# A change to a kernel

A Trainium2 kernel in raw Bass. Each change is traced through the code before it is run; then its result is given, and at the end why.

## The inputs

From the reference program:

~~~python
D_MODEL = 1024
BATCH = 1
SEQ = 256
DEPTH = 1
CHUNK = 64
D_MIX = D_MODEL
GM_GROUPS = 8
GM_GROUP_DIM = 64
GM_WIDTH = GM_GROUPS * GM_GROUP_DIM
GM_BLOCK = 128
DN_HEADS = 4
DN_HEAD_DIM = 128
DN_WIDTH = DN_HEADS * DN_HEAD_DIM
DN_CONV = 4
D_IN = 2 * GM_WIDTH + 4 * DN_WIDTH + 2 * DN_HEADS
D_FF = 2816
EPS = 1e-6
MEM_LEN = 256
FFN_RES_WEIGHT = 0.5
CONV_A_WIDTH = D_MODEL
CONV_A_K = 3
SSM_D_INNER = 2 * D_MODEL
SSM_HEAD_DIM = 64
SSM_HEADS = SSM_D_INNER // SSM_HEAD_DIM
SSM_GROUPS = 4
SSM_STATE = 128
SSM_CONV_K = 4
SSM_CHUNK = 128
SSM_CONV_CH = SSM_D_INNER + 2 * SSM_GROUPS * SSM_STATE
XATTN_HEADS = 4
XATTN_HEAD_DIM = D_MODEL // XATTN_HEADS
XATTN_SCALE = 1.0 / math.sqrt(XATTN_HEAD_DIM)
IN_SIZES = (CONV_A_WIDTH, CONV_A_WIDTH, CONV_A_WIDTH,
            SSM_D_INNER, SSM_CONV_CH, SSM_HEADS,
            D_MODEL, D_MODEL)
D_IN_PROJ = sum(IN_SIZES)
IN_SPLITS = tuple(int(v) for v in np.cumsum(IN_SIZES)[:-1])
_drawn_inputs = setup_inputs
def setup_inputs(seed=0):
    out = dict(first_inputs(seed))
    for name, value in second_inputs(seed + 1).items():
        if name != "x":
            out[name + "_2"] = value
    return out
def setup_inputs(seed=0):
    import zlib
    import numpy as np
    out = dict(_drawn_inputs(seed))
    spreads = {}
    factors = {'gm_ln_g': 2.677,
     'gm_ln_b': 6.944,
     'ffn1_norm_2': 5.396,
     'mix_norm_2': 2.768,
     'ssm_conv_b_2': 4.702,
     'ssm_d_2': 64.0,
     'ssm_norm_2': 19.15,
     'xattn_norm_2': 8.0,
     'mem_norm_2': 8.0,
     'ffn2_norm_2': 21.521,
     'final_norm_2': 7.933}
    for name, (base, spread) in spreads.items():
        noise = np.random.default_rng([zlib.crc32(name.encode()), seed]).standard_normal(out[name].shape)
        drawn = base * np.exp(spread * noise) if base else spread * noise
        out[name] = __import__('jax').numpy.asarray(drawn.astype(out[name].dtype))
    for name, factor in factors.items():
        out[name] = (out[name] * factor).astype(out[name].dtype)
    return out
~~~

## The kernel

This version passes the check below. Parts that the changes do not touch are left out, as marked.

~~~python
from contextlib import ExitStack
import numpy as np
import concourse.bass as bass
from concourse import mybir
F32 = mybir.dt.float32
F32R = mybir.dt.float32r
BF16 = mybir.dt.bfloat16
ALU = mybir.AluOpType
ACT = mybir.ActivationFunctionType
P = 128
T = 256
NT = T // P
D = 1024
KD = D // P
DFF = 2816
KFF = DFF // P
CH = 256
NCH = DFF // CH
RING = 4
SLOT = 2048
EPS = 1e-6
GM_G, GM_C, GM_W = 8, 64, 512
H1, DH1 = 4, 128
TAPS1 = 4
CONV_A_K = 3
SSM_IN, SSM_HD, SSM_H, SSM_G, SSM_N = 2048, 64, 32, 4, 128
# ... lines 27 to 32 stand in the diff
        self.name, self.granules, self.g, self.n = name, granules, g, 512
def plan_stream():
    units, count = {}, [0]
    full = [(0, 1, 2, 3), (4, 5, 6, 7)]
    def add(name, granules=full):
        units[name] = Unit(name, granules, count[0])
        count[0] += len(granules)
# ... lines 40 to 42 left out
        for half in range(2):
# ... lines 44 to 56 left out
    for half in range(2):
        add(f"m2.os{half}.0")
        add(f"m2.os{half}.1", [(8, 9, 10, 11), (12, 13, 14, 15)])
    first, second = [(0, 1, 2, 3)] * 2, [(4, 5, 6, 7)] * 2
# ... lines 61 to 68 left out
B_FFN0, B_MIX1, B_FFN1, B_FFN2, B_MIX2, B_XA, B_FFN3, B_OUT = range(8)
FFN_NORM = (B_FFN0, B_FFN1, B_FFN2, B_FFN3)
# ... lines 71 to 77 left out
def build(nc, w, out, row_scratch):
    units = plan_stream()
# ... lines 80 to 83 left out
        at = place[0]
# ... lines 85 to 88 left out
    ones = sb("ones", [P, P])
    gain = sb("gain", [P, 7, KD])
    dn_gain = sb("dn_gain", [P, 1])
    ss = sb("ss", [P, NT, 2])
    ssg = sb("ssg", [P, NT, 2])
    ms = sb("ms", [P, NT])
    msg = sb("msg", [P, NT])
    rstd = sb("rstd", [P, NT])
    rstd_final = sb("rstd_final", [P, NT])
    rstd_both = sb("rstd_both", [P, NT])
    minus_half = sb("minus_half", [P, NT * H1])
# ... lines 100 to 123 left out
    raw = sb("raw", [P, RING, SLOT])
    whi = sb("whi", [P, RING, SLOT], F32R)
    wlo = sb("wlo", [P, RING, SLOT], F32R)
    x = sb("x", [P, NT, D])
    xT = sb("xT", [P, KD, 2, T], F32R)
    xT_hi, xT_lo = xT[:, :, 0, :], xT[:, :, 1, :]
    scratch = place[0]
    CELL = 4096
    def cell(name, n, shape, dt=F32, plus=0):
        return nc.alloc_sbuf_tensor_at(name, shape, dt, offset=scratch + n * CELL + plus)
    hid_hi = cell("hid_hi", 0, [P, KFF, T], F32R)
# ... lines 135 to 140 stand in the diff
    acc = nc.alloc_psum_tensor("acc", [P, 4, 512], F32)
    work = nc.alloc_psum_tensor("work", [P, 4, 512], F32)
    def sem(name):
        return ctx.enter_context(nc.semaphore(name))
    x_loaded = [sem("x0_loaded"), sem("x1_loaded")]
    ident_loaded, params_loaded = sem("ident_loaded"), sem("params_loaded")
    raw_ready = [sem(f"raw_ready{s}") for s in range(RING)]
    hi_ready = sem("hi_ready")
    lo_even, lo_odd = sem("lo_even"), sem("lo_odd")
    gran_done = sem("gran_done")
    resid_done = sem("resid_done")
    xt_done = sem("xt_done")
    xhi_done, xlo_done = sem("xhi_done"), sem("xlo_done")
    sq_done, squares = sem("sq_done"), sem("squares")
    pool_chain = sem("pool_chain")
    rstd_ready = sem("rstd_ready")
    half_const = sem("half_const")
    silu_done, h_done = sem("silu_done"), sem("h_done")
    hidt_done, hidhi_done, hidlo_done = sem("hidt_done"), sem("hidhi_done"), sem("hidlo_done")
    final1_loaded = sem("final1_loaded")
    final_gained, gained_squared, x_rescaled = sem("final_gained"), sem("gained_squared"), sem("x_rescaled")
    out_stored = sem("out_stored")
    S = Signals(nc, ctx)
    block = ctx.enter_context(nc.Block())
# ... lines 165 to 171 stand in the diff
        kts = u.granules[i]
        return buf[:, (u.g + i) % RING, 0:len(kts) * u.n].rearrange("p (k n) -> p k n", n=u.n)
    def pair(q):
        return [acc[:, 2 * q + t, :] for t in range(NT)]
    def load(sp, u, i, tile, it=None):
        g = u.g + i
        if g >= RING:
# ... lines 179 to 198 stand in the diff
        if g >= RING:
            wait(act, gran_done, g - RING + 1, it, RING)
# ... lines 201 to 236 stand in the diff
        for k in range(4):
            for t in range(NT):
                bank = work[:, 2 * half + k // 2, :]
                at = (k % 2) * T + t * P
                c = half * 512 + k * P
                tr = pe.transpose(bank[:, at:at + P], x[:, t, c:c + P], ident[:, :])
        tr.then_inc(xt_done, 1)
    def xt_tile(half, k):
        return work[:, 2 * half + k // 2, (k % 2) * T:(k % 2 + 1) * T]
    squared = [0]
    def square(act, src, total):
        if squared[0]:
            act.wait_ge(squares, squared[0])
        act.activation(junk[:, 0:src.shape[-1]], src, ACT.Square, accum_out=total).then_inc(squares, 1)
        squared[0] += 1
    def square_x(act, b, half):
        if b:
            act.wait_ge(resid_done, 2 * (b - 1) + half + 1)
            act.wait_ge(rstd_ready, b)
        else:
            act.wait_ge(x_loaded[half], 16)
        for t in range(NT):
            square(act, x[:, t, half * 512:(half + 1) * 512], ss[:, t, half:half + 1])
# ... lines 260 to 266 stand in the diff
                           scale=gain[:, b, kt:kt + 1]).then_inc(xhi_done, 1)
    def rest_xt(dve, b, half):
        for k in range(4):
            kt = 4 * half + k
            if k % 2 == 0:
                dve.wait_ge(xhi_done, 8 * b + kt + 2)
            st = dve.scalar_tensor_tensor(out=xT_lo[:, kt, :], in0=xt_tile(half, k),
                                          scalar=gain[:, b, kt:kt + 1],
                                          in1=xT_hi[:, kt, :].bitcast(F32), op0=ALU.mult, op1=ALU.subtract)
        st.then_inc(xlo_done, 1)
    def residual(dve, b, half, u, banks, alpha):
        residual_half(dve, b, half, u.g + len(u.granules), banks, alpha)
    def residual_half(dve, b, half, granules, banks, alpha):
        dve.wait_ge(gran_done, granules)
        if b == B_MIX2:
            dve.wait_ge(x_rescaled, NT)
        dve.wait_ge(sq_done, 2 * b)
# ... lines 284 to 287 left out
        st.then_inc(resid_done, 1)
    def apply_final1(dve, half):
        c = slice(half * 512, (half + 1) * 512)
        dve.wait_ge(final1_loaded, 16)
        dve.wait_ge(sq_done, 2 * B_FFN2 + half + 1)
# ... lines 293 to 295 left out
    def square_gained(act, half):
        act.wait_ge(final_gained, half + 1)
        for t in range(NT):
            square(act, x[:, t, half * 512:(half + 1) * 512], ssg[:, t, half:half + 1])
# ... lines 300 to 306 stand in the diff
    def link(pool, op):
        op.then_inc(pool_chain, 1)
        chained[0] += 1
        pool.wait_ge(pool_chain, chained[0])
    def reciprocal_rms(pool, b):
        pool.wait_ge(sq_done, 2 * b + 2)
        link(pool, pool.tensor_tensor(ms[:, :], ss[:, :, 0], ss[:, :, 1], ALU.add))
        link(pool, pool.tensor_scalar(ms[:, :], ms[:, :], 1.0 / D, EPS, ALU.mult, ALU.add))
        if b != B_FFN2:
            pool.tensor_tensor(rstd[:, :], ms[:, :], minus_half[:, 0:NT], ALU.pow).then_inc(rstd_ready, 1)
            return
        link(pool, pool.tensor_tensor(rstd_final[:, :], ms[:, :], minus_half[:, 0:NT], ALU.pow))
        pool.wait_ge(gained_squared, 2)
        link(pool, pool.tensor_tensor(msg[:, :], ssg[:, :, 0], ssg[:, :, 1], ALU.add))
        link(pool, pool.tensor_tensor(msg[:, :], msg[:, :], rstd_final[:, :], ALU.mult))
        link(pool, pool.tensor_tensor(msg[:, :], msg[:, :], rstd_final[:, :], ALU.mult))
        link(pool, pool.tensor_scalar(msg[:, :], msg[:, :], 1.0 / D, EPS, ALU.mult, ALU.add))
        link(pool, pool.tensor_tensor(rstd_both[:, :], msg[:, :], minus_half[:, 0:NT], ALU.pow))
        pool.tensor_tensor(rstd[:, :], rstd_both[:, :], rstd_final[:, :], ALU.mult).then_inc(rstd_ready, 1)
    TURNS = 3
    def ffn_loads(sp, f):
        up_tiles, down_tiles = w[f"t_ffn{f}_up"], w[f"t_ffn{f}_down"]
# ... lines 329 to 343 stand in the diff
        up(10)
        for half in range(2):
            for j in range(3):
                for i in range(2):
                    load(sp, units[f"ffn{f}.down{half}.{j}"], i, down_tiles[half])
    ffn_off = (0, 1, 0, 1)
    def ffn_banks(f, c):
        return pair((c + ffn_off[f]) % 2)
    def ffn_hidden_t(pe, f, c, it=None):
        n = NCH * f + c
        wait(pe, h_done, 2 * (n + 1), it, 4)
        if n >= 2:
            wait(pe, hidlo_done, n - 1, it, 2)
        bank = work[:, c % 2, :]
        for kt in range(2):
# ... lines 359 to 362 left out
    def ffn_tensor(pe, f):
        b = FFN_NORM[f]
        def up(c, it=None, halfway=None, after_k=None):
            n = NCH * f + c
            u = units[f"ffn{f}.up{c}"]
            if c >= 2:
                wait(pe, h_done, 2 * (n - 1), it, 4)
            multiply(pe, u, 0, xT_hi, xT_lo, ffn_banks(f, c), True, False, it, after_k)
# ... lines 371 to 380 stand in the diff
            up(3, it, halfway=lambda: ffn_hidden_t(pe, f, 2, it))
            up(4, it, halfway=lambda: ffn_hidden_t(pe, f, 3, it))
        up(9, halfway=lambda: ffn_hidden_t(pe, f, 8))
        up(10, halfway=lambda: ffn_hidden_t(pe, f, 9))
        for half in range(2):
            banks = ffn_banks(f, NCH + half)
            if half == 0:
                pe.wait_ge(h_done, 2 * (NCH * f + 10))
            else:
                pe.wait_ge(h_done, 2 * (NCH * f + 11))
            for j in range(3):
                u = units[f"ffn{f}.down{half}.{j}"]
                if j == 2:
                    pe.wait_ge(hidlo_done, NCH * f + 11)
                elif half == 0 and j == 0:
                    pe.wait_ge(hidlo_done, NCH * f + 10)
                multiply(pe, u, 0, hid_hi, hid_lo, banks, j == 0, False)
                if half == 0 and j == 0:
# ... lines 399 to 405 stand in the diff
            n = NCH * f + c
            wait_unit_done(act, units[f"ffn{f}.up{c}"], it)
            if n:
                wait(act, h_done, 2 * n, it, 4)
            for t in range(NT):
                act.activation(gate_act[:, t, :], ffn_banks(f, c)[t][:, 0:CH], ACT.Silu,
                               scale=rstd[:, t:t + 1]).then_inc(silu_done, 1)
        def round_hidden(c, it=None):
            n = NCH * f + c
            wait(act, hidt_done, n + 1, it, 2)
            at = slice(2 * c, 2 * c + 2) if it is None else bass.ds(it * 4 + 2 * c, 2)
            act.activation(hid_hi[:, at, :].rearrange("p k t -> p (k t)"), work[:, c % 2, :],
                           ACT.Copy).then_inc(hidhi_done, 1)
        def step(c, it=None):
            silu(c - 1, it)
# ... lines 421 to 434 stand in the diff
        step(1)
        step(2)
        with act.Fori(0, TURNS) as it:
# ... lines 438 to 440 left out
        down = [units[f"ffn{f}.down{half}.{j}"] for half in range(2) for j in range(3)] + next_units
# ... lines 442 to 452 left out
        square_x(act, b + 1, 0)
        if b + 1 == B_FFN2:
            square_gained(act, 0)
        split_hi(act, down[4], 0)
        if b + 1 != B_OUT:
            round_xt(act, b + 1, 0)
        split_hi(act, down[4], 1)
# ... lines 460 to 466 stand in the diff
            n = NCH * f + c
            if n >= 2:
                wait(dve, hidt_done, n - 1, it, 2)
            for t in range(NT):
                wait(dve, silu_done, 2 * n + t + 1, it, 4)
                dve.scalar_tensor_tensor(out=hidden[:, c % 2, t, :], in0=ffn_banks(f, c)[t][:, CH:2 * CH],
                                         scalar=rstd[:, t:t + 1], in1=gate_act[:, t, :],
                                         op0=ALU.mult, op1=ALU.mult).then_inc(h_done, 1)
        def rest_hidden(c, it=None):
            n = NCH * f + c
            wait(dve, hidhi_done, n + 1, it, 2)
            at = slice(2 * c, 2 * c + 2) if it is None else bass.ds(it * 4 + 2 * c, 2)
            flat = "p k t -> p (k t)"
            dve.tensor_tensor(hid_lo[:, at, :].rearrange(flat), work[:, c % 2, :],
                              hid_hi[:, at, :].rearrange(flat).bitcast(F32), ALU.subtract).then_inc(hidlo_done, 1)
        def step(c, it=None):
# ... lines 483 to 489 stand in the diff
        with dve.Fori(0, TURNS) as it:
            step(3, it)
            step(4, it)
        step(9)
        down = [units[f"ffn{f}.down{half}.{j}"] for half in range(2) for j in range(3)] + next_units
        product(9)
        split_lo(dve, down[0], 0)
# ... lines 497 to 501 left out
        split_lo(dve, down[3], 0)
        residual(dve, b + 1, 0, down[2], ffn_banks(f, NCH), 0.5)
        if b + 1 == B_FFN2:
            apply_final1(dve, 0)
        split_lo(dve, down[4], 0)
        if b + 1 != B_OUT:
# ... lines 508 to 520 stand in the diff
            step(3, it)
            step(4, it)
        step(9)
        for half in range(2):
            for j in range(3):
# ... lines 526 to 532 stand in the diff
    ya_hi = cell("ya_hi", 2, [P, 4, T], F32R)
    k_tok = cell("k_tok", 3, [P, NT, 512])
# ... lines 535 to 596 left out
    def dlink(op):
        op.then_inc(S["dve_chain"], 1)
        dve_count[0] += 1
        return dve_count[0]
    def dwait(dve, n=None):
        dve.wait_ge(S["dve_chain"], dve_count[0] if n is None else n)
    act_count = [0]
    def alink(op):
        op.then_inc(S["act_chain"], 1)
        act_count[0] += 1
    def await_own(act):
        act.wait_ge(S["act_chain"], act_count[0])
# ... lines 609 to 637 left out
    def conv(dve, n, dst, taps, weight):
        last = [0] * 4
        for s in range(1, taps):
            for blk in range(4):
                if s == 1 and blk % 2 == 0:
                    dve.wait_ge(S["tap_ready"], 4 * convs["dve"] + blk + 2)
                if s > 1:
                    dwait(dve, last[blk])
# ... lines 646 to 656 left out
    def narrow_product(pe, both, n):
        for kt in range(KD):
            mm = pe.matmul(work[0:2 * n, 3, :], both[:, kt, :, :].rearrange("p a n -> p (a n)"),
                           xT[:, kt, :, :].rearrange("p a t -> p (a t)"), start=kt == 0, stop=kt == KD - 1)
        mm.then_inc(S["narrow_product"], 1)
    def narrow_copy(act, n, count):
        act.wait_ge(S["narrow_product"], count)
        act.activation(narrow_sum[0:2 * n, :], work[0:2 * n, 3, :], ACT.Copy).then_inc(S["narrow_copied"], 1)
    def narrow_tokens(pe, n, count, pick, dst):
        pe.wait_ge(S["narrow_copied"], count)
        for t in range(NT):
            for part in range(2):
                c = part * T + t * P
                mm = pe.matmul(dst(t), narrow_sum[0:2 * n, c:c + P], pick, start=part == 0, stop=part == 1)
# ... lines 671 to 673 left out
    def per_head(pe, t, lhsT, rhs, n):
        for h in range(H1):
            mm = pe.matmul(work[:, n, h * P:(h + 1) * P], lhsT(h), rhs(h), start=True, stop=True)
        return mm
    def level_products(pe, level, part):
        for t in range(NT):
            n = H1 * t
            if part == 0:
                pe.wait_ge(S["inv_ready"], NT * (level - 1) + t + 1)
                pe.wait_ge(S["invT_ready"], NT * (level - 1) + t + 1)
                mm = per_head(pe, t, lambda h: lowT[:, n + h, :], lambda h: inv[:, n + h, :], 2 + t)
                mm.then_inc(S["corr_product"], 1)
            elif part == 1:
                pe.wait_ge(S["corr_ready"], NT * (level - 1) + t + 1)
                if level < LEVELS - 1:
                    mm = per_head(pe, t, lambda h: invT[:, n + h, :], lambda h: corr[:, n + h, :], 2 + t)
                    mm.then_inc(S["inv_product"], 1)
# ... lines 691 to 695 left out
            else:
                mm = per_head(pe, t, lambda h: corr[:, n + h, :], lambda h: invT[:, n + h, :], 2 + t)
                mm.then_inc(S["invT_product"], 1)
    def level_updates(dve, level, part):
        mask = level_mask[:, level, :].rearrange("p (a b) -> p a b", a=1).broadcast_to([P, H1, P])
        for t in range(NT):
# ... lines 702 to 706 left out
            elif part == 1 and level < LEVELS - 1:
                dve.wait_ge(S["inv_product"], NT * (level - 1) + t + 1)
                dve.tensor_tensor(inv[:, n, :], inv[:, n, :], product, ALU.subtract).then_inc(S["inv_ready"], 1)
# ... lines 710 to 712 left out
            elif part == 2:
                dve.wait_ge(S["invT_product"], NT * (level - 1) + t + 1)
                dve.tensor_tensor(invT[:, n, :], invT[:, n, :], product, ALU.subtract).then_inc(S["invT_ready"], 1)
# ... lines 716 to 718 left out
    def m1_tensor(pe):
        at = {}
        def run(name, j, pre=None):
            if pre is not None:
                pre()
            u = units["m1." + name]
# ... lines 725 to 731 stand in the diff
            to_features(pe, proj[:, 0, :, :], 0).then_inc(step("k_proj_t"), 1)
        def decay_sums():
# ... lines 734 to 736 left out
            pe.matmul(work[:, 3, 40:48], ones[:, :], log_g, start=True, stop=True).then_inc(step("g_sums"), 1)
# ... lines 738 to 754 left out
        def gram():
            pe.wait_ge(S["kn_feat_ready"], 2)
            for t in range(NT):
                tok = slice(t * P, (t + 1) * P)
                mm = per_head(pe, t, lambda h: kn_feat[:, h, tok], lambda h: kn_feat[:, h, tok], 2 + t)
            mm.then_inc(step("gram_done"), 1)
# ... lines 761 to 772 left out
        def scores():
            pe.wait_ge(S["v_beta_ready"], NT)
            for t in range(NT):
                tok = slice(t * P, (t + 1) * P)
                mm = per_head(pe, t, lambda h: kn_feat[:, h, tok], lambda h: q_feat[:, h, tok], t)
            mm.then_inc(step("scores_done"), 1)
# ... lines 779 to 781 left out
        def gm_mix():
# ... lines 783 to 785 left out
            for t in range(NT):
                for g in range(GM_G):
                    c = slice(g * GM_C, (g + 1) * GM_C)
                    mm = pe.matmul(work[:, t, c], gm_wT[:, g, :], gm_v[:, t, c], start=True, stop=True)
            mm.then_inc(step("gm_mixed"), 1)
# ... lines 791 to 874 left out
        multiply(pe, ub, 0, yb_hi, yb_lo, pair(1), False, True, k0=4)
# ... lines 876 to 911 left out
        alink(act.activation(abs_a, abs_a, ACT.Exp, scale=-1.0))
# ... lines 913 to 1027 left out
        dlink(dve.scalar_tensor_tensor(out=soft, in0=soft, scalar=0.0, in1=abs_a, op0=ALU.max, op1=ALU.add))
        dve.wait_ge(*once("a_ready"))
        dwait(dve)
        dlink(dve.scalar_tensor_tensor(out=log_g, in0=soft, scalar=-1.0, in1=neg_a, op0=ALU.mult, op1=ALU.mult))
# ... lines 1032 to 1277 left out
    def await_read(eng, name):
        if name in READ_BY_VECTOR:
            eng.wait_ge(S["dve_read"], NT * (READ_BY_VECTOR.index(name) + 1))
        else:
            eng.wait_ge(S["act_read"], NT * (READ_BY_SCALAR.index(name) + 1))
# ... lines 1283 to 1293 left out
        for half in range(2):
            for i in range(2):
                load(sp, units[f"m2.oa{half}"], i, w["t_m2_oa"][half])
        for half in range(2):
# ... lines 1298 to 1312 left out
    def m2_tensor(pe):
        at = {}
        def run(name):
            u = units["m2." + name]
            await_banks(pe, name)
# ... lines 1318 to 1324 stand in the diff
                await_read(pe, name)
                for b in before:
                    pe.wait_ge(S[b[0]], b[1])
                to_features(pe, proj[:, slot, :, :], 0).then_inc(S[signal], 1)
# ... lines 1329 to 1334 left out
        def decay_sums():
            pe.wait_ge(*once("la_ready"))
            pe.matmul(work[:, 3, 0:64], up_to[:, :], la, start=True, stop=True)
            mm = pe.matmul(work[:, 3, 64:128], ones[:, :], la, start=True, stop=True)
            for t in range(NT):
                mm = pe.matmul(work[0:SSM_H, 3, P + t * P:P + (t + 1) * P], la[:, t * SSM_H:(t + 1) * SSM_H],
                               up_to[:, :], start=True, stop=True)
            mm.then_inc(step("dt_sums"), 1)
        def cb_products():
# ... lines 1344 to 1346 left out
            for t in range(NT):
                tok = slice(t * P, (t + 1) * P)
                for g in range(SSM_G):
                    mm = pe.matmul(work[:, 2 + t, g * P:(g + 1) * P], B_feat[:, g, tok], C_feat[:, g, tok],
                                   start=True, stop=True)
            mm.then_inc(step("cb_done"), 1)
# ... lines 1353 to 1361 left out
        def y_head(g, t):
            for h in range(HPG):
                c = slice(h * SSM_HD, (h + 1) * SSM_HD)
                mm = pe.matmul(work[:, 2, c], mix[t][:, h, :], x_tok[g][:, t, c], start=True, stop=True)
# ... lines 1366 to 1411 left out
        for g, (first, second) in enumerate(((("b0", 0, 0), ("b0", 0, 2)), (("c1", 0, 3), ("c1", 1, 1)),
                                             (("b1", 0, 0), ("b1", 0, 2)), (("z0", 0, 3), ("z0", 1, 1)))):
# ... lines 1414 to 1426 left out
        for half in range(2):
# ... lines 1428 to 1443 left out
        for half in range(2):
# ... lines 1445 to 1454 left out
        for half in range(2):
# ... lines 1456 to 1521 left out
        alink(act.activation(dt_abs, dt_abs, ACT.Exp, scale=-1.0))
# ... lines 1523 to 1628 left out
        for half in range(2):
# ... lines 1630 to 1708 left out
        dlink(dve.scalar_tensor_tensor(out=dt_, in0=dt_in, scalar=0.0, in1=dt_abs, op0=ALU.max, op1=ALU.add))
# ... lines 1710 to 1784 left out
        for half in range(2):
# ... lines 1786 to 1796 left out
        for half in range(2):
# ... lines 1798 to 1959 left out
    def xa_tensor(pe):
        def run(unit, name, xhi, xlo, at, waits=(None, None)):
# ... lines 1962 to 1967 left out
        def rows_features(name, slot, before, signal):
            def go():
# ... lines 1970 to 1972 left out
                to_features(pe, proj[:, slot, :, :], 0).then_inc(S[signal], 1)
            return go
        def scores(hp):
            def go():
# ... lines 1977 to 1980 left out
                for t in range(NT):
                    for h in range(2):
                        for k in range(2):
                            kt = 4 * hp + 2 * h + k
                            mm = pe.matmul(work[:, 2 + t, h * MEM:(h + 1) * MEM],
                                           query_feat[:, kt, t * P:(t + 1) * P], key_feat[:, kt, :],
                                           start=k == 0, stop=k == 1)
                mm.then_inc(S["scores2"], 1)
# ... lines 1989 to 1998 left out
        def weighted(hp):
            def go():
# ... lines 2001 to 2003 left out
                for t in range(NT):
                    for h in range(2):
                        for m in range(NT):
                            c = slice((2 * hp + h) * XDH, (2 * hp + h + 1) * XDH)
                            mm = pe.matmul(work[:, 2 + t, h * XDH:(h + 1) * XDH],
                                           probs_T[:, hp, 2 * h + m, t * P:(t + 1) * P], value[:, m, c],
                                           start=m == 0, stop=m == NT - 1)
                mm.then_inc(S["weighted"], 1)
# ... lines 2012 to 2026 left out
        def x_features(half):
            def go():
                if half == 0:
                    pe.wait_ge(S["mem_split"], 8)
# ... lines 2031 to 2037 stand in the diff
            ((S["mem_split"], 4), (S["mem_split"], 8)))
# ... lines 2039 to 2045 stand in the diff
                                            (1, 0): scores(1)})
        run("v1", "v1x", memT_hi, memT_lo, {(0, 0): probs_features(0), (0, 2): probs_features(1),
# ... lines 2048 to 2057 left out
    def xa_scalar(act):
        def split(name, i):
            split_hi(act, units["xa." + name], i)
        def evac(unit, name, dst, scale):
            wait_unit_done(act, units["xa." + unit])
            for t in range(NT):
                act.activation(dst[:, t, :], m2_banks(name)[t], ACT.Copy,
                               scale=scale[:, t:t + 1]).then_inc(S["act_read"], 1)
        def features(signal, n, dst, at, ready):
            act.wait_ge(S[signal], n)
            for j in range(2):
                act.activation(flat(dst[:, at + 2 * j:at + 2 * j + 2, :]), bank(j), ACT.Copy).then_inc(S[ready], 1)
# ... lines 2070 to 2090 left out
        act.wait_ge(rstd_ready, B_XA + 1)
# ... lines 2092 to 2119 left out
        act.dma_start(gfinal2_row[:, :], w["r_final"][1:2, :].broadcast_to([P, D])).then_inc(S["final_row"], 16)
    def attn_scale(act, hp):
        act.wait_ge(S["weighted"], hp + 1)
        act.wait_ge(S["inv_sum_ready"], hp + 1)
        for t in range(NT):
            for h in range(2):
                n = 4 * hp + 2 * t + h
                c = (2 * hp + h) * XDH
                act.activation(attn[:, t, c:c + XDH], work[:, 2 + t, h * XDH:(h + 1) * XDH], ACT.Copy,
                               scale=inv_sum[:, n:n + 1]).then_inc(S["attn_ready"], 1)
    def attn_round(act, hp):
        act.wait_ge(S["attn_t"], hp + 1)
        for j in range(2):
            act.activation(flat(attnT_hi[:, 4 * hp + 2 * j:4 * hp + 2 * j + 2, :]), bank(j),
                           ACT.Copy).then_inc(S["attn_rounded"], 1)
    def xa_vector(dve):
        def split(name):
            split_lo(dve, units["xa." + name], 0)
        def maxima(hp):
# ... lines 2139 to 2144 left out
            dwait(dve)
            dlink(dve.tensor_scalar(minus_max[:, n], row_max[:, n], -SCALE, None, ALU.mult))
            dwait(dve)
            dve.sem_inc(S["max_ready"], 1)
# ... lines 2149 to 2152 left out
        def rest(hp):
            for j in range(2):
                dve.wait_ge(S["attn_rounded"], 2 * hp + j + 1)
                k = slice(4 * hp + 2 * j, 4 * hp + 2 * j + 2)
                dve.tensor_tensor(flat(attnT_lo[:, k, :]), bank(j), flat(attnT_hi[:, k, :]).bitcast(F32),
                                  ALU.subtract).then_inc(S["attn_split"], 1)
# ... lines 2159 to 2184 left out
    PARAMS = [(up_to[:, :], w["c_up_to"]), (below[:, :], w["c_below"]),
              (level_mask[:, :, :], w["c_levels"]), (ba_raw[:, :, :], w["p_ba"]), (m1_conv[:, :, :], w["p_m1_conv"]),
              (gm_bias[:, :], w["p_gm_bias"]), (gm_wT[:, :, :], w["p_gm_wT"]), (dn_gain[:, :], w["p_dn_gain"]),
              (gm_rows[:, :, :], everywhere(w["r_gm"], 2)), (dn_rows[:, :, :], everywhere(w["r_dn"], 2)),
              (m_ssm_conv[:, :, :], w["p_ssm_conv"]), (m_ssm_bias[:, :], w["p_ssm_bias"]),
              (m_conv_a[:, :, :], w["p_conv_a"]), (ssm_gain[:, :], w["p_ssm_gain"]),
# ... lines 2191 to 2243 stand in the diff
        ffn_loads(sp, 2)
        m2_loads(sp)
        ffn_loads(sp, 3)
        finish_sync(sp)
    @block.scalar
    def _(act):
# ... lines 2250 to 2260 left out
    def _(dve):
# ... lines 2262 to 2271 left out
    def _(pool):
# ... lines 2273 to 2275 left out
        ffn_pool(pool, 1, [units["ffn2.up0"]])
        ffn_pool(pool, 2, [units["m2.B"]])
# ... lines 2278 to 2287 stand in the diff
                m1_tensor(pe)
            elif f == 2:
                m2_tensor(pe)
# ... lines 2291 to 2303 left out
def by_partition(v):
    return v.reshape(-1, P).T
def tiles(m, n=512):
    K, N = m.shape
    return m.reshape(K // P, P, N // n, n).transpose(2, 1, 0, 3).reshape(N // n, P, K // P * n)
def ffn_up_tiles(gate, up):
    both = np.stack([m.reshape(KD, P, NCH, CH) for m in (gate, up)], axis=3)
# ... lines 2311 to 2316 stand in the diff
    downs = [a[k][0] for k in ("ffn1_w_down", "ffn2_w_down", "ffn1_w_down_2", "ffn2_w_down_2")]
    for f in range(4):
        out[f"t_ffn{f}_up"] = ffn_up_tiles(*ups[f])
# ... lines 2320 to 2360 left out
~~~

## The check

Each version is built for the chip and then run in the instruction-level simulator with its race detector on. The run must end, and the outputs must be finite and agree with the reference within bounds. A version can fail by a data race, a semaphore race, a deadlock, NaN or inf, wrong values, a read of memory that it has not written, or a refusal by the build. The simulator fills memory that was never written with NaN and refuses most reads of bytes that still belong to an earlier tile.

## Change 1, to the kernel above

~~~diff
--- before.py
+++ after.py
@@ -27,6 +27,8 @@
 HPG = SSM_H // SSM_G
 SSM_CONV_K = 4
 XH, XDH, MEM = 4, 256, 256
+RUN_IN = 9
+FIRST_HI, FIRST_LO, FIRST_XLO = 3, (2, 1), 6
 SOLVE_LEVELS = [2 ** i for i in range(7)]
 class Unit:
     def __init__(self, name, granules, g):
@@ -135,6 +137,7 @@
     hid_lo = cell("hid_lo", 6, [P, KFF, T], F32R)
     gate_act = cell("gate_act", 12, [P, NT, CH])
     hidden = cell("hidden", 13, [P, 2, NT, CH])
+    x_first = cell("x_first", 14, [P, KD, T])
     gfinal_row = cell("gfinal_row", 23, [P, D])
     gfinal2_row = cell("gfinal2_row", 23, [P, D])
     assert scratch + 24 * CELL <= 229344, scratch
@@ -165,7 +168,7 @@
     def wait(eng, s, value, it=None, per=0):
         eng.wait_ge(s, value if it is None else it * per + value)
     def wait_lo(eng, g, it=None):
-        wait(eng, lo_odd if g % 2 else lo_even, g // 2 + 1, it, RING // 2)
+        wait(eng, lo_odd if g % 2 else lo_even, g // 2 + 1 + FIRST_LO[g % 2], it, RING // 2)
     def wait_unit_done(eng, u, it=None):
         wait(eng, gran_done, u.g + len(u.granules), it, RING)
     def granule(buf, u, i):
@@ -179,20 +182,26 @@
             wait_lo(sp, g - RING, it)
         kt0, n = u.granules[i][0] * u.n, len(u.granules[i]) * u.n
         sp.dma_start(raw[:, g % RING, 0:n], tile[:, kt0:kt0 + n]).then_inc(raw_ready[g % RING], 16)
-    PART = SLOT // 2
-    def load_first(sp, tile):
-        for part, signal in enumerate((S["first_loaded"], raw_ready[0])):
-            c = slice(part * PART, (part + 1) * PART)
-            sp.dma_start(raw[:, 0, c], tile[:, c]).then_inc(signal, 16)
-    def split_hi_first(act, part):
-        act.wait_ge(raw_ready[0] if part else S["first_loaded"], 16)
-        c = slice(part * PART, (part + 1) * PART)
-        act.activation(whi[:, 0, c], raw[:, 0, c], ACT.Copy).then_inc(hi_ready if part else S["first_hi"], 1)
-    def split_lo_first(dve, part):
-        dve.wait_ge(hi_ready if part else S["first_hi"], 1)
-        c = slice(part * PART, (part + 1) * PART)
-        dve.tensor_tensor(wlo[:, 0, c], raw[:, 0, c], whi[:, 0, c].bitcast(F32),
-                          ALU.subtract).then_inc(lo_even if part else S["first_lo"], 1)
+    KT = 512
+    def first_piece(buf, granule, kts):
+        return buf[:, granule, kts[0] * KT:(kts[-1] + 1) * KT]
+    def load_first(sp, granule, kts, tile, signal):
+        at = 4 * granule * KT
+        sp.dma_start(first_piece(raw, granule, kts), tile[:, at + kts[0] * KT:at + (kts[-1] + 1) * KT]).then_inc(signal, 16)
+    def split_hi_first(act, granule, kts, loaded, signal):
+        act.wait_ge(loaded, 16)
+        act.activation(first_piece(whi, granule, kts), first_piece(raw, granule, kts), ACT.Copy).then_inc(signal, 1)
+    def split_lo_first(eng, granule, kts, ready, signal):
+        eng.wait_ge(*ready)
+        eng.tensor_tensor(first_piece(wlo, granule, kts), first_piece(raw, granule, kts),
+                          first_piece(whi, granule, kts).bitcast(F32), ALU.subtract).then_inc(signal, 1)
+    def round_first(act, kt):
+        act.activation(xT_hi[:, kt, :], x_first[:, kt, :], ACT.Copy, scale=gain[:, 0, kt:kt + 1]).then_inc(xhi_done, 1)
+    def rest_first(dve, kt):
+        dve.wait_ge(xhi_done, kt + 1)
+        dve.scalar_tensor_tensor(out=xT_lo[:, kt, :], in0=x_first[:, kt, :], scalar=gain[:, 0, kt:kt + 1],
+                                 in1=xT_hi[:, kt, :].bitcast(F32), op0=ALU.mult,
+                                 op1=ALU.subtract).then_inc(xlo_done, 1)
     def split_hi(act, u, i, it=None):
         g = u.g + i
         wait(act, raw_ready[g % RING], 16 * (g // RING + 1), it, 16)
@@ -201,36 +210,49 @@
         act.activation(granule(whi, u, i), granule(raw, u, i), ACT.Copy).then_inc(hi_ready, 1)
     def split_lo(eng, u, i, it=None):
         g = u.g + i
-        wait(eng, hi_ready, g + 1, it, RING)
+        wait(eng, hi_ready, g + 1 + FIRST_HI, it, RING)
         eng.tensor_tensor(granule(wlo, u, i), granule(raw, u, i), granule(whi, u, i).bitcast(F32),
                           ALU.subtract).then_inc(lo_odd if g % 2 else lo_even, 1)
     def multiply(pe, u, i, xhi, xlo, banks, start, stop, it=None, after_k=None, k0=0):
-        first_granule = u.g + i == 0
-        if first_granule:
-            pe.wait_ge(S["first_lo"], 1)
-        else:
-            wait_lo(pe, u.g + i, it)
+        wait_lo(pe, u.g + i, it)
         hi, lo = granule(whi, u, i), granule(wlo, u, i)
         kts = u.granules[i]
         for j, kt in enumerate(kts):
             kt -= k0
-            if first_granule and j == 2:
-                wait_lo(pe, 0)
-            for t in range(NT):
-                tok = slice(t * P, (t + 1) * P)
+            for t in range(NT):
                 first, last = start and j == 0, stop and j == len(kts) - 1
-                pe.matmul(banks[t][:, 0:u.n], xhi[:, kt, tok], hi[:, j, :], start=first, stop=False)
-                pe.matmul(banks[t][:, 0:u.n], xhi[:, kt, tok], lo[:, j, :], start=False, stop=False)
-                mm = pe.matmul(banks[t][:, 0:u.n], xlo[:, kt, tok], hi[:, j, :], start=False, stop=last)
+                mm = triple(pe, banks[t][:, 0:u.n], xhi, xlo, kt, t, hi[:, j, :], lo[:, j, :], first, last)
             if after_k is not None and j in after_k:
                 after_k[j]()
         mm.then_inc(gran_done, 1)
+    def triple(pe, to, xhi, xlo, kt, t, hi, lo, first, last):
+        tok = slice(t * P, (t + 1) * P)
+        pe.matmul(to, xhi[:, kt, tok], hi, start=first, stop=False)
+        pe.matmul(to, xhi[:, kt, tok], lo, start=False, stop=False)
+        return pe.matmul(to, xlo[:, kt, tok], hi, start=False, stop=last)
+    def multiply_first(pe, u, banks):
+        for kt in range(KD):
+            i, j = divmod(kt, 4)
+            if kt in (0, 1, 2):
+                pe.wait_ge(lo_even, kt + 1)
+            elif kt in (4, 6):
+                pe.wait_ge(lo_odd, kt // 2 - 1)
+            pe.wait_ge(xlo_done, kt + 1)
+            hi, lo = granule(whi, u, i), granule(wlo, u, i)
+            for t in range(NT):
+                mm = triple(pe, banks[t], xT_hi, xT_lo, kt, t, hi[:, j, :], lo[:, j, :], kt == 0, kt == KD - 1)
+            if j == 3:
+                mm.then_inc(gran_done, 1)
+    def multiply_by_token(pe, u, i, xhi, xlo, banks):
+        wait_lo(pe, u.g + i)
+        hi, lo = granule(whi, u, i), granule(wlo, u, i)
+        kts = u.granules[i]
+        for t in range(NT):
+            for j, kt in enumerate(kts):
+                mm = triple(pe, banks[t], xhi, xlo, kt, t, hi[:, j, :], lo[:, j, :], False, j == len(kts) - 1)
+            mm.then_inc(gran_done, 1)
     def transpose_x(pe, b, half):
-        if b == 0:
-            pe.wait_ge(x_loaded[half], 16)
-            if half == 0:
-                pe.wait_ge(ident_loaded, 16)
-        elif b == B_FFN2:
+        if b == B_FFN2:
             pe.wait_ge(final_gained, half + 1)
         else:
             pe.wait_ge(resid_done, 2 * (b - 1) + half + 1)
@@ -260,7 +282,7 @@
         act.wait_ge(squares, squared[0])
         act.sem_inc(sq_done, 1)
     def round_xt(act, b, half):
-        act.wait_ge(xt_done, 2 * b + half + 1)
+        act.wait_ge(xt_done, 2 * (b - 1) + half + 1)
         for k in range(4):
             kt = 4 * half + k
             act.activation(xT_hi[:, kt, :], xt_tile(half, k), ACT.Copy,
@@ -300,7 +322,7 @@
         act.wait_ge(squares, squared[0])
         act.sem_inc(gained_squared, 1)
     def rescale_x(act):
-        act.wait_ge(xt_done, 2 * B_FFN2 + 2)
+        act.wait_ge(xt_done, 2 * B_FFN2)
         for t in range(NT):
             act.activation(x[:, t, :], x[:, t, :], ACT.Copy, scale=rstd_final[:, t:t + 1]).then_inc(x_rescaled, 1)
     chained = [0]
@@ -329,15 +351,22 @@
         def up(c, it=None):
             tile = up_tiles[c] if it is None else up_tiles[bass.ds(it * 2 + c, 1)].rearrange("a p n -> (a p) n")
             for i in range(2):
-                if f == 0 and c == 0 and i == 0:
-                    load_first(sp, tile)
-                else:
-                    load(sp, units[f"ffn{f}.up{c}"], i, tile, it)
-        up(0)
-        up(1)
+                load(sp, units[f"ffn{f}.up{c}"], i, tile, it)
         if f == 0:
+            load_first(sp, 0, (0,), up_tiles[0], S["first_w0"])
+            load_first(sp, 0, (1,), up_tiles[0], S["first_w1"])
+            load_first(sp, 0, (2, 3), up_tiles[0], raw_ready[0])
+            load_first(sp, 1, (0, 1), up_tiles[0], S["second_w"])
+            load_first(sp, 1, (2, 3), up_tiles[0], raw_ready[1])
+            load(sp, units["ffn0.up1"], 0, up_tiles[1])
+            load_x(sp, 0)
+            load_x(sp, 1)
+            load(sp, units["ffn0.up1"], 1, up_tiles[1])
             for dst, src in PARAMS:
                 sp.dma_start(dst, src).then_inc(params_loaded, 16)
+        else:
+            up(0)
+            up(1)
         with sp.Fori(0, 4) as it:
             up(2, it)
             up(3, it)
@@ -371,10 +400,14 @@
             if halfway is not None:
                 halfway()
             multiply(pe, u, 1, xT_hi, xT_lo, ffn_banks(f, c), False, True, it)
-        pe.wait_ge(xlo_done, 2 * b + 1)
         def second_half():
             transpose_x(pe, b, 1)
-        up(0, after_k={2 if b == B_FFN2 else 1: second_half}, halfway=lambda: pe.wait_ge(xlo_done, 2 * b + 2))
+        if f == 0:
+            multiply_first(pe, units["ffn0.up0"], ffn_banks(0, 0))
+            pe.wait_ge(ident_loaded, 16)
+        else:
+            pe.wait_ge(xlo_done, FIRST_XLO + 2 * b + 1)
+            up(0, after_k={2 if b == B_FFN2 else 1: second_half}, halfway=lambda: pe.wait_ge(xlo_done, FIRST_XLO + 2 * b + 2))
         up(1, halfway=lambda: ffn_hidden_t(pe, f, 0))
         up(2, halfway=lambda: ffn_hidden_t(pe, f, 1))
         with pe.Fori(0, TURNS) as it:
@@ -399,7 +432,10 @@
                     ffn_hidden_t(pe, f, 10)
                 if half == 1 and j == 0 and b + 1 != B_OUT:
                     transpose_x(pe, b + 1, 0)
-                multiply(pe, u, 1, hid_hi, hid_lo, banks, False, j == 2)
+                if f == 3 and half == 1 and j == 2:
+                    multiply_by_token(pe, u, 1, hid_hi, hid_lo, banks)
+                else:
+                    multiply(pe, u, 1, hid_hi, hid_lo, banks, False, j == 2)
     def ffn_scalar(act, f, next_units):
         b = FFN_NORM[f]
         def silu(c, it=None):
@@ -421,14 +457,15 @@
             split_hi(act, units[f"ffn{f}.up{c + 1}"], 0, it)
             round_hidden(c - 1, it)
             split_hi(act, units[f"ffn{f}.up{c + 1}"], 1, it)
-        round_xt(act, b, 1)
+        if b:
+            round_xt(act, b, 1)
+        if b == B_FFN2:
+            square_gained(act, 1)
+        split_hi(act, units[f"ffn{f}.up1"], 0)
+        split_hi(act, units[f"ffn{f}.up1"], 1)
         if b == 0:
             square_x(act, 0, 0)
             square_x(act, 0, 1)
-        elif b == B_FFN2:
-            square_gained(act, 1)
-        split_hi(act, units[f"ffn{f}.up1"], 0)
-        split_hi(act, units[f"ffn{f}.up1"], 1)
         act.wait_ge(rstd_ready, b + 1)
         if b == B_FFN2:
             rescale_x(act)
@@ -460,7 +497,8 @@
         for u in down[5:]:
             split_hi(act, u, 0)
             split_hi(act, u, 1)
-        square_x(act, b + 1, 1)
+        if b + 1 != B_OUT:
+            square_x(act, b + 1, 1)
     def ffn_vector(dve, f, next_units):
         b = FFN_NORM[f]
         def product(c, it=None):
@@ -483,7 +521,8 @@
             product(c - 1, it)
             split_lo(dve, units[f"ffn{f}.up{c + 1}"], 0, it)
             rest_hidden(c - 1, it)
-        rest_xt(dve, b, 1)
+        if b:
+            rest_xt(dve, b, 1)
         split_lo(dve, units[f"ffn{f}.up1"], 0)
         step(1)
         step(2)
@@ -508,13 +547,16 @@
             rest_xt(dve, b + 1, 0)
         for u in down[5:]:
             split_lo(dve, u, 0)
-        residual(dve, b + 1, 1, down[5], ffn_banks(f, NCH + 1), 0.5)
+        if b + 1 != B_OUT:
+            residual(dve, b + 1, 1, down[5], ffn_banks(f, NCH + 1), 0.5)
         if b + 1 == B_FFN2:
             apply_final1(dve, 1)
     def ffn_pool(pool, f, next_units):
         def step(c, it=None):
             split_lo(pool, units[f"ffn{f}.up{c + 1}"], 1, it)
         step(0)
+        if f == 0:
+            reciprocal_rms(pool, 0)
         step(1)
         step(2)
         with pool.Fori(0, TURNS) as it:
@@ -526,7 +568,8 @@
                 split_lo(pool, units[f"ffn{f}.down{half}.{j}"], 1)
         for u in next_units:
             split_lo(pool, u, 1)
-        reciprocal_rms(pool, FFN_NORM[f] + 1)
+        if f < 3:
+            reciprocal_rms(pool, FFN_NORM[f] + 1)
     S8 = NT * H1
     proj = cell("proj", 0, [P, 2, NT, 512])
     k_feat = cell("k_feat", 2, [P, H1, T])
@@ -725,7 +768,7 @@
             for i in range(2):
                 sides = {k: at[(name, i, k)] for k in range(4) if (name, i, k) in at}
                 if name == "k":
-                    pe.wait_ge(xlo_done, 2 * B_MIX1 + i + 1)
+                    pe.wait_ge(xlo_done, FIRST_XLO + 2 * B_MIX1 + i + 1)
                 multiply(pe, u, i, xT_hi, xT_lo, m1_banks(j), i == 0, i == 1, None, sides)
         def k_features():
             pe.wait_ge(S["proj_ready"], 2)
@@ -1318,7 +1361,7 @@
             for i in range(2):
                 sides = {k: at[(name, i, k)] for k in range(4) if (name, i, k) in at}
                 if name == "B":
-                    pe.wait_ge(xlo_done, 2 * B_MIX2 + i + 1)
+                    pe.wait_ge(xlo_done, FIRST_XLO + 2 * B_MIX2 + i + 1)
                 multiply(pe, u, i, xT_hi, xT_lo, m2_banks(name), i == 0, i == 1, None, sides)
         def features(name, slot, before, signal):
             def go():
@@ -2031,7 +2074,7 @@
                 transpose_x(pe, B_XA, half)
             return go
         def k0_features():
-            pe.wait_ge(xlo_done, 2 * B_XA + 1)
+            pe.wait_ge(xlo_done, FIRST_XLO + 2 * B_XA + 1)
             rows_features("k0", 0, [], "k_t")()
         pe.wait_ge(resid_done, 2 * (B_XA - 1) + 1)
         run("k0", "k0", memT_hi, memT_lo, {(0, 3): x_features(0), (1, 1): x_features(1)},
@@ -2039,7 +2082,7 @@
         pe.wait_ge(resid_done, 2 * (B_XA - 1) + 2)
         run("k1", "k1", memT_hi, memT_lo, {(0, 1): k0_features})
         run("q0", "q0", xT_hi, xT_lo, {(0, 1): rows_features("k1", 1, [("key_feat_ready", 2)], "k_t")},
-            ((xlo_done, 2 * B_XA + 1), (xlo_done, 2 * B_XA + 2)))
+            ((xlo_done, FIRST_XLO + 2 * B_XA + 1), (xlo_done, FIRST_XLO + 2 * B_XA + 2)))
         run("q1", "q1", xT_hi, xT_lo, {(0, 1): rows_features("q0", 0, [("key_feat_ready", 4)], "q_t"),
                                        (1, 0): scores(0)})
         run("v0", "v0x", memT_hi, memT_lo, {(0, 1): rows_features("q1", 1, [("query_feat_ready", 2)], "q_t"),
@@ -2191,53 +2234,113 @@
               (ssm_rows[:, :, :], everywhere(w["r_ssm"], 3)), (mem_gain[:, :], w["p_mem_gain"]),
               (fold[:, :], w["c_fold"])]
     def start_scalar(act):
+        act.dma_start(gain[:, :, :], w["p_gains"]).then_inc(S["gains_loaded"], 16)
+        for part, kts in enumerate(((0, 2), (2, 8))):
+            c = slice(*kts)
+            act.dma_start(x_first[:, c, :], w["t_x"][:, c, :]).then_inc(S[f"x_first{part}"], 16)
         act.dma_start(ident[:, :], w["c_ident"]).then_inc(ident_loaded, 16)
-        act.dma_start(gain[:, :, :], w["p_gains"]).then_inc(S["gains_loaded"], 16)
-        load_x(act, 1)
         act.wait_ge(half_const, 2)
         alink(act.activation(junk[:, 0:NT * H1], minus_half[:, :], ACT.Copy))
         await_own(act)
-        u0 = units["ffn0.up0"]
-        split_hi_first(act, 0)
+        split_hi_first(act, 0, (0,), S["first_w0"], hi_ready)
         act.wait_ge(S["gains_loaded"], 16)
-        round_xt(act, 0, 0)
-        split_hi_first(act, 1)
-        split_hi(act, u0, 1)
+        act.wait_ge(S["x_first0"], 16)
+        round_first(act, 0)
+        split_hi_first(act, 0, (1,), S["first_w1"], hi_ready)
+        round_first(act, 1)
+        split_hi_first(act, 0, (2, 3), raw_ready[0], hi_ready)
+        act.wait_ge(S["x_first1"], 16)
+        round_first(act, 2)
+        round_first(act, 3)
+        split_hi_first(act, 1, (0, 1), S["second_w"], hi_ready)
+        round_first(act, 4)
+        round_first(act, 5)
+        split_hi_first(act, 1, (2, 3), raw_ready[1], hi_ready)
+        round_first(act, 6)
+        round_first(act, 7)
     def start_vector(dve):
-        split_lo_first(dve, 0)
-        rest_xt(dve, 0, 0)
-        split_lo_first(dve, 1)
+        split_lo_first(dve, 0, (0,), (hi_ready, 1), lo_even)
+        rest_first(dve, 0)
+        split_lo_first(dve, 0, (1,), (hi_ready, 2), lo_even)
+        rest_first(dve, 1)
+        split_lo_first(dve, 0, (2, 3), (hi_ready, 3), lo_even)
+        rest_first(dve, 2)
+        rest_first(dve, 3)
+        split_lo_first(dve, 1, (0, 1), (hi_ready, 4), lo_odd)
+        for kt in (4, 5, 6, 7):
+            rest_first(dve, kt)
     def start_pool(pool):
         pool.memset(ones[:, :], 1.0).then_inc(half_const, 1)
         pool.memset(minus_half[:, :], -0.5).then_inc(half_const, 1)
         pool.wait_ge(half_const, 2)
-        split_lo(pool, units["ffn0.up0"], 1)
-        reciprocal_rms(pool, 0)
+        pool.wait_ge(lo_odd, 1)
+        split_lo_first(pool, 1, (2, 3), (hi_ready, 5), lo_odd)
+    def start_tensor(pe):
+        pe.wait_ge(half_const, 2)
+        for _ in range(RUN_IN):
+            pe.matmul(work[:, 3, 0:P], ones[:, :], ones[:, :], start=True, stop=True)
     def load_x(eng, half):
         c = slice(half * 512, (half + 1) * 512)
         eng.dma_start(x[:, :, c], w["x"][0, :, c].rearrange("(t p) d -> p t d", p=P)).then_inc(x_loaded[half], 16)
-    out_tile = cell("out_tile", 0, [P, NT, D])
-    out_done = [sem(f"out{t}_done") for t in range(NT)]
+    out_tile = cell("out_tile", 14, [P, NT, D])
+    FRONT, BACK = slice(0, 512), slice(512, D)
+    BACK_BANKS = ffn_banks(3, NCH + 1)
     def finish_vector(dve):
+        def residual_out(t):
+            dve.wait_ge(gran_done, units["ffn3.down1.2"].g + 2 + t)
+            dve.scalar_tensor_tensor(out=x[:, t, BACK], in0=BACK_BANKS[t], scalar=0.5, in1=x[:, t, BACK],
+                                     op0=ALU.mult, op1=ALU.add).then_inc(resid_done, 1)
+        def gained(t):
+            dve.wait_ge(resid_done, 2 * B_OUT + t)
+            dlink(dve.tensor_tensor(out_tile[:, t, BACK], x[:, t, BACK], gfinal2_row[:, BACK], ALU.mult))
+        def mean_square(t):
+            dve.wait_ge(sq_done, 2 * B_OUT + 2 + t)
+            dve.scalar_tensor_tensor(out=msg[:, t:t + 1], in0=ss[:, t, 1:2], scalar=1.0 / D, in1=ms[:, t:t + 1],
+                                     op0=ALU.mult, op1=ALU.add).then_inc(S["out_ms"], 1)
+        def scaled(t):
+            dve.wait_ge(rstd_ready, B_OUT + t + 1)
+            dve.tensor_scalar(out_tile[:, t, BACK], out_tile[:, t, BACK], rstd[:, t:t + 1], None,
+                              ALU.mult).then_inc(S["out_back"], 1)
         dve.wait_ge(S["final_row"], 16)
-        dve.wait_ge(resid_done, 2 * B_OUT)
-        for t in range(NT):
-            dve.tensor_tensor(out_tile[:, t, :], x[:, t, :], gfinal2_row[:, :], ALU.mult).then_inc(S["out_gained"], 1)
-        dve.wait_ge(S["out_gained"], NT)
-        dve.wait_ge(rstd_ready, B_OUT + 1)
-        dve.tensor_scalar(out_tile[:, 1, :], out_tile[:, 1, :], rstd[:, 1:2], None, ALU.mult).then_inc(out_done[1], 1)
+        dve.wait_ge(resid_done, 2 * B_OUT - 1)
+        for t in range(NT):
+            dve.tensor_tensor(out_tile[:, t, FRONT], x[:, t, FRONT], gfinal2_row[:, FRONT],
+                              ALU.mult).then_inc(S["out_gained"], 1)
+        dve.wait_ge(sq_done, 2 * B_OUT + 1)
+        dlink(dve.tensor_scalar(ms[:, :], ss[:, :, 0], 1.0 / D, EPS, ALU.mult, ALU.add))
+        dwait(dve)
+        residual_out(0)
+        gained(0)
+        mean_square(0)
+        residual_out(1)
+        gained(1)
+        dwait(dve)
+        scaled(0)
+        mean_square(1)
+        scaled(1)
+    def finish_pool(pool):
+        for t in range(NT):
+            pool.wait_ge(S["out_ms"], t + 1)
+            pool.tensor_tensor(rstd[:, t:t + 1], msg[:, t:t + 1], minus_half[:, 0:1], ALU.pow).then_inc(rstd_ready, 1)
     def finish_scalar(act):
-        act.wait_ge(S["out_gained"], 1)
-        act.wait_ge(rstd_ready, B_OUT + 1)
-        act.activation(out_tile[:, 0, :], out_tile[:, 0, :], ACT.Copy, scale=rstd[:, 0:1]).then_inc(out_done[0], 1)
+        for t in range(NT):
+            act.wait_ge(resid_done, 2 * B_OUT + t)
+            square(act, x[:, t, BACK], ss[:, t, 1:2])
+            act.wait_ge(squares, squared[0])
+            act.sem_inc(sq_done, 1)
+        act.wait_ge(S["out_gained"], NT)
+        for t in range(NT):
+            act.wait_ge(rstd_ready, B_OUT + t + 1)
+            alink(act.activation(out_tile[:, t, FRONT], out_tile[:, t, FRONT], ACT.Copy, scale=rstd[:, t:t + 1]))
+            await_own(act)
+            act.dma_start(out[0, t * P:(t + 1) * P, FRONT], out_tile[:, t, FRONT]).then_inc(out_stored, 16)
     def finish_sync(sp):
         for t in range(NT):
-            sp.wait_ge(out_done[t], 1)
-            sp.dma_start(out[0, t * P:(t + 1) * P, :], out_tile[:, t, :]).then_inc(out_stored, 16)
-        sp.wait_ge(out_stored, 16 * NT)
+            sp.wait_ge(S["out_back"], t + 1)
+            sp.dma_start(out[0, t * P:(t + 1) * P, BACK], out_tile[:, t, BACK]).then_inc(out_stored, 16)
+        sp.wait_ge(out_stored, 16 * 2 * NT)
     @block.sync
     def _(sp):
-        load_x(sp, 0)
         ffn_loads(sp, 0)
         m1_loads(sp)
         ffn_loads(sp, 1)
@@ -2278,10 +2381,10 @@
         m2_pool(pool)
         xa_pool(pool)
         ffn_pool(pool, 3, [])
+        finish_pool(pool)
     @block.tensor
     def _(pe):
-        transpose_x(pe, 0, 0)
-        pe.wait_ge(half_const, 2)
+        start_tensor(pe)
         for f in (0, 1, 2, 3):
             ffn_tensor(pe, f)
             if f == 0:
@@ -2311,6 +2414,7 @@
     return both.transpose(2, 1, 0, 3, 4).reshape(NCH, P, KD * 2 * CH)
 def layout(a):
     out = {"x": a["x"], "mem": a["mem_2"]}
+    out["t_x"] = a["x"][0].T.reshape(KD, P, T).transpose(1, 0, 2)
     gate_up = [a["ffn1_w_gate_up_2"][0], a["ffn2_w_gate_up_2"][0]]
     ups = [(a["ffn1_w_gate"][0], a["ffn1_w_up"][0]), (a["ffn2_w_gate"][0], a["ffn2_w_up"][0])]
     ups += [(m[:, :DFF], m[:, DFF:]) for m in gate_up]
~~~

### Trace

1. Hunks, in order.
- Constants `RUN_IN`, `FIRST_HI=3`, `FIRST_LO=(2,1)`, `FIRST_XLO=6`.
- `x_first`, cell 14, [P,8,256].
- `wait_lo` and `split_lo` gain offsets.
- First-granule helpers in pieces: raw/whi/wlo slots 0 and 1, xT.
- `multiply` simplified; `triple`, `multiply_first`, `multiply_by_token` added (acc banks, `gran_done`).
- `transpose_x`, `round_xt`, `rescale_x`: `xt_done` two lower.
- `ffn_loads`: new start order; x loads move to sync.
- `ffn_tensor/scalar/vector/pool`: block 0 start and FFN3 tail.
- `xlo_done` +6 in m1, m2, xa.
- `start_*`, `finish_*`; `out_tile` moves to cell 14; `t_x` added.

2. Space. `x_first` takes 8*256*4 = 8192 bytes, cells 14 and 15. `hid_hi` takes 22528 bytes (cells 0 to 5.5), `hid_lo` 6 to 11.5, `gate_act` half of 12, `hidden` exactly 13 and the gain rows 23. FFN0 does not touch 14 or 15. Printed lines do not show whether a `PARAMS` target lies there; the declarations are left out. Later mixer writes there follow the PE's waits on `xlo_done`, which follow every `rest_first` read.

3. Does `hi_ready` still count right? ScalarE increments it for (0), (1), (2,3) of granule 0 and two pieces of granule 1: 5 where two granules counted 2. The excess is 3. Granule 2 waits 2+1+3 = 6, granule 3 waits 7. In a Fori turn only the constant shifts, so it agrees at every trip.

4. `lo_even`: three increments for granule 0, excess 2; granule 2 waits 1+1+2 = 4. `lo_odd`: DVE for (0,1), Pool for (2,3), excess 1; granule 3 waits 1+1+1 = 3. Two engines increment `lo_odd`: can a wait for 1 be met by Pool's? No: `pool.wait_ge(lo_odd, 1)` precedes Pool's piece. All later odd granules are Pool's and even ones DVE's.

5. `raw_ready[0]` and `[1]` get 16 once, from the (2,3) pieces; the others use their own semaphores. Granule 4 waits 32 on slot 0, matching its second load. Its DMA waits `lo_even` >= 3, so all three pieces have been read. Granule 5 waits `lo_odd` >= 2, covering both engines. `load_first` for granule 1 starts at 4*1*512 = 2048 of the 4096-wide tile: right.

6. `multiply_first`: kt 0, 1, 2 wait `lo_even` 1, 2, 3; kt 3 is in the third piece. kt 4 waits `lo_odd` 1, kt 6 waits 2. Each waits `xlo_done` kt+1. Start is set only at kt 0, once per acc bank, stop at kt 7; `gran_done` rises at kt 3 and 7, total 2. ScalarE's rewrite of `whi` slot 0 waits 1, slot 1 waits 2. No excess arises.

7. x in transposed form: `x[0].T.reshape(KD, P, T).transpose(1, 0, 2)` gives [p,k,t] = x[t,128k+p], what the transposes made. `round_first(0)` follows waits on `gains_loaded` and `x_first0`, and k 2 onward on `x_first1`. DVE sees both through `xhi_done`. ScalarE's start waits only on DMAs and `half_const`, so no cycle exists with DVE or Pool. `t_x` enters the dictionary `layout` returns; how `w` is declared is left out.

8. `xhi_done` gets 8 in block 0, as before; `rest_xt` for b=1 starts at 8+2. `xlo_done` gets 8 instead of 2, excess 6, applied in FFN1 to 3, m1, m2 and xa. `xt_done` gets 0 instead of 2: `round_xt` for b=1 waits 1 and 2, and `rescale_x` waits 6 = 2*(3-1)+2. All agree.

9. Who orders x itself now? Sync loads both halves; `square_x(0, half)` waits `x_loaded[half]`. DVE's first residual, b=1, waits `sq_done` 2, so it follows both loads. PE transposes wait `resid_done`. `ident_loaded` is waited for by PE after `multiply_first`, before any transpose.

10. Does the reordered start deadlock? ScalarE splits up1 twice (`hi_ready` 7), squares, then waits `rstd_ready` 1. Pool splits (2,3), then up1 granule 1 at `hi_ready` 7, then waits `sq_done` 2 in `reciprocal_rms`. Sync issues up1 and x without waits. It closes.

11. Run-in matmuls write work bank 3 columns 0..127 from `ones`, after `half_const` 2. Nobody reads the result; bank 3 is next written by PE itself, and the Trainium skill states that matmuls complete in program order. Banks 0 and 1 have no earlier user before the first `ffn_hidden_t`.

12. Tail, PE: `multiply_by_token` raises `gran_done` to u.g+2 after token 0 and u.g+3 after token 1; `residual_out(t)` waits `.g + 2 + t`. DVE reads acc bank 2 while PE writes bank 3. The Trainium skill's PSUM page puts collisions at bank and quadrant, so two banks are clean. `ffn_banks(3,12)` is pair((12+1)%2), the same pair as in the tensor code.

13. Tail counts. `resid_done`: 13 after half 0, then 14, 15; `gained` and ScalarE wait 14+t. `sq_done`: 14 through block 6, 15 after half 0, then 16, 17; the waits are 15, 16, 17. `rstd_ready`: 7 after block 6 (`f < 3` skips the old eighth), then 8, 9; the waits are 8+t.

14. Same-engine hazards on DVE. The Trainium skill's VectorE page says the drain does not make a read after write safe. `ms` is dlinked and `dwait` follows; x BACK is read after `resid_done`; `out_tile` BACK is rescaled after a `dwait` counting both `gained`. `mean_square` hands `msg` to Pool by `out_ms`. Every pair has a wait.

15. Does `ms` or `ss` collide with the old Pool reads? `square_x(7,0)` waits `rstd_ready` 7, and DVE's `ms` write waits the resulting `sq_done` 15. `rstd` is rewritten only after `out_ms`; silu reads finished through `silu_done` and DVE's own products through `h_done`, which PE awaited before the last granules. Ordered.

16. Deadlock in the tail? DVE: residual 0, mean 0, residual 1, then `scaled(0)` needs Pool's first pow, then `mean_square(1)` needs ScalarE's second square, which needs `resid_done` 15, already given. ScalarE waits for rstd only after both squares. No cycle.

17. Output. FRONT is written by DVE, scaled by ScalarE, stored after `await_own`; BACK is scaled by DVE, stored after `out_back`. Four DMAs of 16 meet the wait of 64. `out_tile` at cell 14 no longer overlaps `hid_hi`, which PE still reads while FRONT is written: the move is needed and done. The sum ss0/D+EPS+ss1/D is the right mean square.

18. Weighing. No count disagrees. The riskiest new access is the early FRONT write of `out_tile`, closed by `cell("out_tile", 14, ...)`, and next the mixed `lo_odd`, closed by `pool.wait_ge(lo_odd, 1)`. What remains is the unseen users of cells 14 and 15. The forecast is a pass.

Verdict before the run: it passes the check (chance of passing: 88 in 100).

### Result

The version passed the check. It also gave the right result on a Trainium2 chip.

## Why change 1 passed

A near version failed with a semaphore race:

~~~text
SemaphoreRace: Pool (I-3898) increments semaphore 110:lo_odd from 1 to 2 and is not ordered after PE (I-4387)'s wait for it >= 1, which can be met by DVE (I-2403) (incremented it to 1) and also by this update: on hardware the wait may pass after either.
~~~

From that version to this one:

~~~diff
--- before.py
+++ after.py
@@ -2274,4 +2274,5 @@
         pool.memset(minus_half[:, :], -0.5).then_inc(half_const, 1)
         pool.wait_ge(half_const, 2)
+        pool.wait_ge(lo_odd, 1)
         split_lo_first(pool, 1, (2, 3), (hi_ready, 5), lo_odd)
     def start_tensor(pe):
~~~

`lo_odd` is where it could most easily have broken. DVE raises it after the (0,1) piece of granule 1 and Pool after the (2,3) piece, while `multiply_first` waits for `lo_odd` 1 at kt 4 and 2 at kt 6. In `start_pool`, `pool.wait_ge(lo_odd, 1)` stands before Pool's piece. Only DVE can supply that first count, so DVE alone can meet PE's wait for 1, and 2 means both pieces.

The near version lacks only that line. Both splits then hang on `hi_ready` (4 for DVE, 5 for Pool), and DVE still has `rest_first` work in front of its piece. The message says PE's wait for >= 1 can be met by DVE and also by Pool's update. The rule behind the message: an increment that the wait did not count, and by which it can also be met, must be ordered after the wait or after the increments that the wait counted.

Whether the near version would give wrong numbers on a chip is not run. PE also waits `xlo_done` 5 at kt 4. DVE issues that increment after its (0,1) split, and the Trainium skill calls the VectorE queue strict FIFO, so harm there is doubtful.

The other counts agree: `FIRST_HI` 3 is 5-2, `FIRST_LO` is (3-1, 2-1), and `FIRST_XLO` 6 is 8-2.

The trace in hindsight. The forecast was right. Step 4 decided it: it asked whether Pool could meet the wait for 1 and closed that with the very line the near version lacks.

Step 7 is false in "ScalarE's start waits only on DMAs and `half_const`": `await_own(act)` also waits for `act_chain` 1, which ScalarE's own `alink` raises, so no cycle follows. Step 9's "PE transposes wait `resid_done`" is not true of `B_FFN2`, where `transpose_x` waits `final_gained`; the ordering after the x loads is not changed by that.

Step 2 rested on left-out declarations and mixer code for cells 14 and 15, and step 7 on the unseen declaration of `w`. Step 13's counts through block 6 include left-out parts. The pass settles for the checker that `t_x` is declared and cells 14 and 15 are free when used; the chip's right result agrees.

To carry over. When one engine's piece of work is split between two engines that raise the same semaphore, check that each intermediate value a third engine waits for can come from one engine only, through a wait that orders the second increment after the first or after the third engine's wait.
